# A change to a kernel

A Trainium2 kernel in raw Bass. Each change is traced through the code before it is run; then its result is given, and at the end why.

## The inputs

From the reference program:

~~~python
D_MODEL = 1024
BATCH = 1
SEQ = 256
DEPTH = 1
HEAD_DIM = 64
DIFF_WIDTH = D_MODEL // 2
DIFF_V_DIM = 2 * HEAD_DIM
N_DIFF_HEADS = DIFF_WIDTH // DIFF_V_DIM
MOBA_WIDTH = D_MODEL - DIFF_WIDTH
N_MOBA_HEADS = MOBA_WIDTH // HEAD_DIM
MIX_WIDTH = DIFF_WIDTH + MOBA_WIDTH
DQ_COLS = N_DIFF_HEADS * 2 * HEAD_DIM
DK_COLS = N_DIFF_HEADS * 2 * HEAD_DIM
DV_COLS = N_DIFF_HEADS * DIFF_V_DIM
MQ_COLS = N_MOBA_HEADS * HEAD_DIM
MK_COLS = N_MOBA_HEADS * HEAD_DIM
MV_COLS = N_MOBA_HEADS * HEAD_DIM
IN_WIDTH = DQ_COLS + DK_COLS + DV_COLS + MQ_COLS + MK_COLS + MV_COLS
Q_BLOCK = 128
MOBA_Q_BLOCK = 64
MOBA_BLOCK = 256
MOBA_TOPK = 3
N_BUCKETS = 32
MAX_DISTANCE = 128
N_BIAS_HEADS = N_DIFF_HEADS + N_MOBA_HEADS
N_GROUPS = 4
EXPERTS_PER_GROUP = 8
N_EXPERTS = N_GROUPS * EXPERTS_PER_GROUP
EXPERT_TOPK = 2
EXPERT_FF = D_MODEL // 2
EPS = 1e-6
NEG = -1e30
kernel_name = "hymba_diff_moba_hmoe_block"
_drawn_inputs = setup_inputs
def setup_inputs(seed: int = 0) -> dict:
    key = jax.random.key(seed)
    ks = jax.random.split(key, 24)
    f32 = jnp.float32
    nrm = lambda k, shape, s: jax.random.normal(k, shape, f32) * s
    gain = lambda k, shape: 1.0 + 0.05 * jax.random.normal(k, shape, f32)
    d = D_MODEL
    return {
        "x": nrm(ks[0], (BATCH, SEQ, d), 1.0),
        "c": nrm(ks[1], (BATCH, d), 1.0),
        "w_ada": nrm(ks[2], (DEPTH, d, 6 * d), 0.5 * d ** -0.5),
        "b_ada": nrm(ks[3], (DEPTH, 6 * d), 0.01),
        "pre_mix_gain": gain(ks[4], (DEPTH, d)),
        "post_mix_gain": gain(ks[5], (DEPTH, d)),
        "pre_ffn_gain": gain(ks[6], (DEPTH, d)),
        "post_ffn_gain": gain(ks[7], (DEPTH, d)),
        "w_in": nrm(ks[8], (DEPTH, d, IN_WIDTH), d ** -0.5),
        "lambda_q1": nrm(ks[9], (DEPTH, HEAD_DIM), 0.1),
        "lambda_k1": nrm(ks[10], (DEPTH, HEAD_DIM), 0.1),
        "lambda_q2": nrm(ks[11], (DEPTH, HEAD_DIM), 0.1),
        "lambda_k2": nrm(ks[12], (DEPTH, HEAD_DIM), 0.1),
        "diff_head_gain": gain(ks[13], (DEPTH, DIFF_V_DIM)),
        "w_out": nrm(ks[14], (DEPTH, MIX_WIDTH, d), MIX_WIDTH ** -0.5),
        "rel_bias": nrm(ks[15], (N_BUCKETS, N_BIAS_HEADS), 0.5),
        "w_group": nrm(ks[16], (DEPTH, d, N_GROUPS), d ** -0.5),
        "b_group": nrm(ks[17], (DEPTH, N_GROUPS), 0.01),
        "w_expert": nrm(ks[18], (DEPTH, d, N_EXPERTS), d ** -0.5),
        "b_expert": nrm(ks[19], (DEPTH, N_EXPERTS), 0.01),
        "w_gate": nrm(ks[20], (DEPTH, N_EXPERTS, d, EXPERT_FF), d ** -0.5),
        "w_up": nrm(ks[21], (DEPTH, N_EXPERTS, d, EXPERT_FF), d ** -0.5),
        "w_down": nrm(ks[22], (DEPTH, N_EXPERTS, EXPERT_FF, d), EXPERT_FF ** -0.5),
    }
def setup_inputs(seed=0):
    import zlib
    import numpy as np
    out = dict(_drawn_inputs(seed))
    spreads = {}
    factors = {'post_ffn_gain': 4.15,
     'lambda_q1': 8.0,
     'lambda_k1': 2.767,
     'b_group': 3.262,
     'b_expert': 2.959}
    for name, (base, spread) in spreads.items():
        noise = np.random.default_rng([zlib.crc32(name.encode()), seed]).standard_normal(out[name].shape)
        drawn = base * np.exp(spread * noise) if base else spread * noise
        out[name] = jnp.asarray(drawn.astype(out[name].dtype))
    for name, factor in factors.items():
        out[name] = (out[name] * factor).astype(out[name].dtype)
    return out
~~~

## The kernel

This version passes the check below. Parts that the changes do not touch are left out, as marked.

~~~python
import math
from contextlib import ExitStack
import concourse.bass as bass
from concourse import mybir
P = 128
SEQ, D = 256, 1024
TT = SEQ // P
DC = D // P
HEAD = 64
N_DIFF, N_MOBA = 4, 8
N_BIAS = N_DIFF + N_MOBA
PAIRS = N_DIFF + N_MOBA // 2
N_BUCKETS, MAX_DISTANCE = 32, 128
N_GROUPS, PER_GROUP = 4, 8
N_EXPERTS = N_GROUPS * PER_GROUP
FF = D // 2
FC = FF // P
EPS, NEG = 1e-6, -1e30
# ... lines 19 to 24 stand in the diff
PASSES = SEQ // SLOTS
def prologue_units():
    units = [("ada", 0, k) for k in range(DC)]
    ada2 = [("ada", a, k) for a in (1, 2) for k in range(DC)]
# ... lines 29 to 56 left out
def build(nc, x, c, w_ada, b_ada, pre_mix_gain, post_mix_gain, pre_ffn_gain, post_ffn_gain, w_in,
# ... lines 58 to 62 left out
    with ctx:
        def sb(name, shape, dt=f32, at=ctx):
            return at.enter_context(nc.sbuf_tensor(name, shape, dt))
        def sem(name):
            return ctx.enter_context(nc.semaphore(name))
# ... lines 68 to 73 left out
        Hn = sb("Hn", [P, TT, D])
        G2 = sb("G2", [P, D])
        ident = sb("ident", [P, P])
        ones = sb("ones", [P, P])
        ident16 = sb("ident16", [P, P], bf16)
        stack2 = sb("stack2", [P, SLOTS])
        before = sb("before", [P, P])
# ... lines 81 to 84 left out
        st = sb("st", [P, 64])
        epsb = sb("epsb", [P, 1])
        hgain = sb("hgain", [P, 1])
# ... lines 88 to 98 left out
        hT = sb("hT", [P, DC, SEQ], at=early)
        MOD = sb("MOD", [P, 5 * D], at=early)
        MODG = sb("MODG", [P, D], at=early)
        gain = sb("gain", [P, 3, D], at=early)
        qkT = sb("qkT", [P, 16, SEQ], at=early)
        toe = sb("toe", [P, N_BIAS, SEQ], at=early)
        S = sb("S", [P, 2, 2, 3 * P], at=early)
        PT = sb("PT", [P, 2, 3 * P], at=early)
        tabT = sb("tabT", [N_BIAS, N_BUCKETS], at=early)
        line = sb("line", [N_BIAS, 3 * P], at=early)
        flip = sb("flip", [P, P], at=early)
# ... lines 110 to 116 stand in the diff
        GU = sb("GU", [P, 2 * FF])
        SG = sb("SG", [P, FC * SLOTS])
        HID = sb("HID", [P, FC, SLOTS])
        HT = sb("HT", [P, FC, 2, SLOTS], f32r)
        YH = sb("YH", [P, D], f32r)
        YL = sb("YL", [P, D], f32r)
        OH = sb("OH", [P, 2, TT, 2 * SLOTS], bf16)
        OG = sb("OG", [P, 2, TT, 2 * SLOTS])
        ST = sb("ST", [P, 2, SEQ], f32r)
# ... lines 126 to 145 stand in the diff
        hi_ready, lo_ready, split_used = sem("hi_ready"), sem("lo_ready"), sem("split_used")
        onehot_ready, prep_mm, gather_mm, scatT_ready, xt_ready = (
            sem(n) for n in ("onehot_ready", "prep_mm", "gather_mm", "scatT_ready", "xt_ready"))
        gu_read, gt_mm, silu_ready, hid_step, hid_ready = (
            sem(n) for n in ("gu_read", "gt_mm", "silu_ready", "hid_step", "hid_ready"))
        zero_ready, acc_zero, xh_ready, part_ready, rest_ready, h3_ready = (
            sem(n) for n in ("zero_ready", "acc_zero", "xh_ready", "part_ready", "rest_ready", "h3_ready"))
# ... lines 153 to 158 stand in the diff
                pair(i)
        def all_passes(eng, one_pass):
            one_pass(0)
            most = eng.value_load(maxcnt[0:1, 0:1], min_val=0, max_val=SEQ)
            for p in range(1, PASSES):
                with eng.If(most > SLOTS * p):
# ... lines 165 to 181 left out
        def _(sp):
            def load(n, source):
                k = source.shape[1]
                sp.dma_start(W[slot_of(n)][:].rearrange("p (k f) -> p k f", k=k), source).then_inc(unit_in[slot_of(n)], 16)
            def wait_reader(n):
                kind, a, b = UNITS[n]
# ... lines 188 to 199 stand in the diff
                    load(n, w_in[0].rearrange("(h k p) n -> h p k n", h=2, p=P)[b][:, :, a * 512:(a + 1) * 512])
                else:
                    load(n, w_out[0].rearrange("(h k p) n -> h p k n", h=4, p=P)[a])
# ... lines 203 to 217 left out
            for p in range(1, PASSES):
                with sp.If(most > SLOTS * p):
                    stream(p)
            out_v = out[0].rearrange("(t p) d -> p t d", p=P)
            for t in range(TT):
                sp.wait_ge(final_row, t + 1)
                sp.dma_start(out_v[:, t, :], Hn[:, t, :]).then_inc(stored, 16)
# ... lines 225 to 232 stand in the diff
            nc.gpsimd.affine_select(out=ident[:], in_=ones[:], compare_op=ALU.is_equal, fill=0.0, base=0,
                                    pattern=[[-1, P]], channel_multiplier=1).then_inc(consts, 1)
            nc.gpsimd.affine_select(out=flip[:], in_=ones[:], compare_op=ALU.is_equal, fill=0.0, base=1 - P,
                                    pattern=[[1, P]], channel_multiplier=1).then_inc(consts, 1)
            nc.gpsimd.affine_select(out=before[:], in_=ones[:], compare_op=ALU.is_gt, fill=0.0, base=0,
                                    pattern=[[1, P]], channel_multiplier=-1).then_inc(consts, 1)
            nc.gpsimd.iota(slot_no[:], pattern=[[0, 2], [1, SLOTS]], base=0, channel_multiplier=0,
# ... lines 240 to 248 stand in the diff
            spread = buckets()
            for lo, hi, b in spread:
                nc.gpsimd.tensor_scalar(line[:, 255 - hi:256 - lo], ones[0:N_BIAS, 0:1].to_broadcast([N_BIAS, hi - lo + 1]),
                                        tabT[:, b:b + 1], None, ALU.mult).then_inc(table_set, 1)
            pool.wait_ge(table_set, len(spread))
# ... lines 254 to 259 stand in the diff
                pool.wait_ge(cur_ready, m)
                if not isinstance(n, int) or n:
                    pool.wait_ge(onehot_ready, n * (2 * TT))
# ... lines 263 to 286 left out
        def _(act):
            def broadcast(row, n):
# ... lines 289 to 302 stand in the diff
                act.dma_start(wr[:, :, 0:N_GROUPS], w_group[0].rearrange("(k p) n -> p k n", p=P)).then_inc(router_in, 16)
                act.dma_start(wr[:, :, N_GROUPS:], w_expert[0].rearrange("(k p) n -> p k n", p=P)).then_inc(router_in, 16)
                act.dma_start(brow[:, 0:N_GROUPS], b_group).then_inc(router_in, 16)
                act.dma_start(brow[:, N_GROUPS:], b_expert).then_inc(router_in, 16)
            act.wait_ge(c_in, 16)
            nc.scalar.activation(cS[:], cT[:], ACT.Silu).then_inc(c_silu, 1)
            def root_mean(n, source, squares):
                nc.scalar.activation(squares, source, ACT.Square, accum_out=st[:, n:n + 1]).then_inc(stat_sq, 1)
                act.wait_ge(stat_sq, n + 1)
                nc.scalar.activation(st[:, n:n + 1], st[:, n:n + 1], ACT.Sqrt, bias=epsb[:], scale=1.0 / D).then_inc(stat_std, 1)
            act.wait_ge(x_in, 16)
# ... lines 314 to 341 stand in the diff
                    for t, cols in ((0, slice(0, P)), (1, slice(P, 3 * P))):
                        col = 16 + 8 * (g % 2) + 2 * t + m
# ... lines 344 to 375 stand in the diff
                        act.wait_ge(rest_ready, t + 1)
                    nc.scalar.copy(H3[:, part, t, :], Hn[:, t, :]).then_inc(part_ready, 1)
            act.wait_ge(group_sub, 1)
            nc.scalar.activation(rt[:, 0, :, 0:N_GROUPS], rt[:, 0, :, 0:N_GROUPS], ACT.Exp).then_inc(group_exp, 1)
            act.wait_ge(pair_sub, 1)
            nc.scalar.activation(st[:, 44:46], st[:, 44:46], ACT.Exp).then_inc(pair_exp, 1)
            act.wait_ge(pos_mm, 1)
            def one_pass(p):
# ... lines 384 to 427 left out
                end = N_EXPERTS * (p + 1)
# ... lines 429 to 437 left out
        def _(dve):
            steps = [0]
            def link(ins):
                steps[0] += 1
                ins.then_inc(dve_step, 1)
                dve.wait_ge(dve_step, steps[0])
            def ada(n):
                _, a, k = ADA_ORDER[n]
                at = UNIT_AT[ADA_ORDER[n]]
                dve.wait_ge(unit_in[slot_of(at)], 16 * uses_of(at))
                if n:
                    dve.wait_ge(ada_used, n)
                if a < 2:
                    m = MOD[:, a * UW:(a + 1) * UW]
                    nc.vector.scalar_tensor_tensor(m, W[slot_of(at)][:, :], cS[:, k:k + 1], m,
                                                   ALU.mult, ALU.add).then_inc(ada_used, 1)
                else:
                    link(nc.vector.scalar_tensor_tensor(MOD[:, 4 * D:5 * D], W[slot_of(at)][:, 0:D], cS[:, k:k + 1],
# ... lines 456 to 464 stand in the diff
                dve.wait_ge(stat_std, n + 1)
                nc.vector.reciprocal(st[:, 48 + n:49 + n], st[:, n:n + 1]).then_inc(stat_inv, 1)
            def modulate(t, scale, shift, n):
                dve.wait_ge(stat_inv, n + 1)
                link(nc.vector.scalar_tensor_tensor(Hn[:, t, :], X[:, t, :], st[:, 48 + n:49 + n], scale, ALU.mult, ALU.mult))
                nc.vector.tensor_tensor(Hn[:, t, :], Hn[:, t, :], shift, ALU.add).then_inc(h_ready, 1)
            inverse(0)
            inverse(1)
            dve.wait_ge(gain_in, 64)
            dve.wait_ge(mod_mm, 1)
            link(nc.vector.scalar_tensor_tensor(MOD[:, D:2 * D], PS[:, 2:4, :].rearrange("p b f -> p (b f)"), 1.0, gain[:, 0, :],
                                                ALU.add, ALU.mult))
# ... lines 477 to 484 stand in the diff
            dve.wait_ge(lam_exp, 1)
            link(nc.vector.tensor_tensor(st[:, 12:13], st[:, 11:12], st[:, 10:11], ALU.subtract))
# ... lines 487 to 505 stand in the diff
                        bias = toe[:, g:g + 1, j].to_broadcast([P, 2, j.stop - j.start])
# ... lines 507 to 513 stand in the diff
                                            negate=True).then_inc(negmax, 1)
            def probabilities(g):
                dve.wait_ge(exp_ready, 4 * (g + 1))
                s0 = 16 + 8 * (g % 2)
                inv = 32 + 4 * (g % 2)
                link(nc.vector.reciprocal(st[:, inv:inv + 4], st[:, s0 + 4:s0 + 8]))
                if g < N_DIFF:
                    for t in range(2):
                        link(nc.vector.tensor_tensor(st[:, 40 + t:41 + t], st[:, inv + 2 * t + 1:inv + 2 * t + 2], st[:, 13:14], ALU.mult))
                for t, cols in ((0, slice(0, P)), (1, slice(P, 3 * P))):
                    for m in range(2):
                        e = S[:, g % 2, m, cols]
                        r = st[:, inv + 2 * t + m:inv + 2 * t + m + 1]
                        if g < N_DIFF and m == 1:
                            r = st[:, 40 + t:41 + t]
                        ins = nc.vector.tensor_scalar(e, e, r, None, ALU.mult)
                        if g >= N_DIFF:
                            ins.then_inc(prob_ready, 1)
                        elif m == 1:
                            link(ins)
                    if g < N_DIFF:
# ... lines 535 to 552 stand in the diff
                inverse(4 + t)
                modulate(t, MOD[:, 4 * D:5 * D], MOD[:, 3 * D:4 * D], 4 + t)
# ... lines 555 to 655 left out
            for t in range(TT):
                inverse(6 + t)
                dve.wait_ge(stat_inv, 7 + t)
                link(nc.vector.scalar_tensor_tensor(Hn[:, t, :], ACC[:, t, :], st[:, 54 + t:55 + t], G2[:], ALU.mult, ALU.mult))
                nc.vector.tensor_tensor(Hn[:, t, :], Hn[:, t, :], X[:, t, :], ALU.add).then_inc(final_row, 1)
        @block.tensor
        def _(pe):
# ... lines 663 to 673 stand in the diff
                last.then_inc(mod_mm, 1)
# ... lines 675 to 681 stand in the diff
                    pe.wait_ge(h_ready, first_h + t + 1)
                    for half in range(2):
                        for k in range(4):
                            last = nc.tensor.transpose(PS[:, bank + 2 * t + half, k * P:(k + 1) * P],
                                                       Hn[:, t, (4 * half + k) * P:(4 * half + k + 1) * P], ident[:])
# ... lines 687 to 728 stand in the diff
            def transpose_probabilities(g):
                pe.wait_ge(prob_ready, 4 * (g + 1))
                if g:
                    pe.wait_ge(pt_ready, g)
                for m in range(1 if g < N_DIFF else 2):
                    for n in range(3):
                        last = nc.tensor.transpose(PS[:, 4 + m, n * P:(n + 1) * P], S[:, g % 2, m, n * P:(n + 1) * P], ident[:])
# ... lines 736 to 744 stand in the diff
                    jobs = []
                    for m in range(2):
                        c0 = 512 + (2 * (g - N_DIFF) + m) * HEAD
                        jobs.append((m, slice(64 * m, 64 * m + 64), Hn[:, 0, c0:c0 + HEAD], Hn[:, 1, c0:c0 + HEAD]))
                for m, rows, v0, v1 in jobs:
# ... lines 750 to 785 stand in the diff
                lg = PS[:, 0, t * 36:(t + 1) * 36]
                for k in range(DC):
                    nc.tensor.matmul(lg, hT[:, k, t * P:(t + 1) * P], wr[:, k, :], start=(k == 0), stop=False)
                last = nc.tensor.matmul(lg, ones[0:1, :], brow[0:1, :], start=False, stop=True)
            last.then_inc(logit_mm, 1)
# ... lines 791 to 800 left out
            for b in range(4):
                last = nc.tensor.matmul(PS[:, 4 + b, :], ones[:], GU[:, 0:512], start=True, stop=True)
            last.then_inc(acc_zero, 1)
            pe.wait_ge(h3_ready, TT)
            def one_pass(p):
                def gather(n, buf, turn):
# ... lines 807 to 809 left out
                    for k in range(DC):
                        for t in range(TT):
                            for part in range(3):
                                last = nc.tensor.matmul(PS[:, 2, k * SLOTS:(k + 1) * SLOTS], H3[:, part, t, k * P:(k + 1) * P],
# ... lines 814 to 816 left out
                def transpose_gate_up(n):
                    pe.wait_ge(gu_read, n + 1)
                    for q in range(2 * FC):
                        last = nc.tensor.matmul(PS[:, 0, q * SLOTS:(q + 1) * SLOTS], GU[:, q * P:(q + 1) * P], stack2[:],
                                                start=True, stop=True)
                    last.then_inc(gt_mm, 1)
                def prepare(buf):
                    for t in range(TT):
                        nc.tensor.transpose(PS[:, 1, :].bitcast(bf16)[:, t * P:(t + 1) * P], OH[:, buf, t, :], ident16[:])
                    for t in range(TT):
                        last = nc.tensor.matmul(PS[:, 1, SEQ:SEQ + 1], OG[:, buf, t, :], ones[:, 0:1],
                                                start=(t == 0), stop=(t == TT - 1))
                    last.then_inc(prep_mm, 1)
                def scatter(n, buf):
                    pe.wait_ge(yl_ready, n + 1)
                    for t in range(TT):
                        for half in range(2):
                            for y in (YH, YL):
                                last = nc.tensor.matmul(PS[:, 4 + 2 * t + half, :], ST[:, buf, t * P:(t + 1) * P],
# ... lines 836 to 838 left out
                def unit(n, at, outs):
                    for high in (True, False):
                        pe.wait_ge(hi_ready if high else lo_ready, n + 1)
                        w = WH[:, at % SPLITS, :] if high else WL[ring_slot(0, at)][:]
                        for q in range(4):
                            bank, lhsT, begin, end = outs(q, high)
# ... lines 845 to 904 left out
~~~

## The check

Each version is built for the chip and then run in the instruction-level simulator with its race detector on. The run must end, and the outputs must be finite and agree with the reference within bounds. A version can fail by a data race, a semaphore race, a deadlock, NaN or inf, wrong values, a read of memory that it has not written, or a refusal by the build. The simulator fills memory that was never written with NaN and refuses most reads of bytes that still belong to an earlier tile.

## Change 1, to the kernel above

~~~diff
--- before.py
+++ after.py
@@ -19,6 +19,7 @@
 LAMBDA_INIT = 0.8 - 0.6 * math.exp(-0.3 * 0)
 UW = 2048
 RING = 12
+AHEAD = 4
 UPE = 6
 SPLITS = 4
 SLOTS = 64
@@ -110,7 +111,7 @@
         lams = PT[:, 0, 0:4 * HEAD].rearrange("p (n d) -> p n d", n=4)
         early.close()
         sq = MOD[:, 0:D]
-        rs = MOD[:, D:2 * D]
+        diag = MOD[:, D:2 * D].rearrange("p (n q) -> p n q", n=N_DIFF * TT)
         WH = sb("WH", [P, SPLITS, UW], f32r)
         H3 = sb("H3", [P, 3, TT, D], bf16)
         XT = sb("XT", [P, DC, 2, SLOTS], f32r)
@@ -126,20 +127,22 @@
         gcol = sb("gcol", [P, 2])
         junk = W[0][:, 0:D]
         PS = ctx.enter_context(nc.psum_tensor("PS", [P, 8, 512], f32))
+        OUT = PS[:, 0:4, :].rearrange("p (t n) f -> p t (n f)", t=TT)
         ACC = PS[:, 4:8, :].rearrange("p (t n) f -> p t (n f)", t=TT)
         line_dram = nc.dram_tensor("line_dram", [N_BIAS, 3 * P], f32).ap()
         unit_in = [sem(f"unit_in{s}") for s in range(RING)]
         ada_used, win_used = sem("ada_used"), sem("win_used")
         c_in, x_in, ada_b_in, gain_in, tab_in, lam_in = (sem(n) for n in ("c_in", "x_in", "ada_b_in", "gain_in", "tab_in", "lam_in"))
         router_in, hgain_in, line_out, toe_in = (sem(n) for n in ("router_in", "hgain_in", "line_out", "toe_in"))
-        mod_zero, consts, table_set, pool_step = (sem(n) for n in ("mod_zero", "consts", "table_set", "pool_step"))
+        mod_zero, rest_zero, consts, table_set, pool_step = (sem(n) for n in ("mod_zero", "rest_zero", "consts", "table_set", "pool_step"))
         c_silu, toe_mm, toe_ready, mod_mm, mod_row = (sem(n) for n in ("c_silu", "toe_mm", "toe_ready", "mod_mm", "mod_row"))
         stat_sq, stat_std, stat_inv = sem("stat_sq"), sem("stat_std"), sem("stat_inv")
         h_ready, hT_mm, hT_ready = sem("h_ready"), sem("hT_mm"), sem("hT_ready")
         proj_ready, lam_sum, lam_exp, lam_ready = (sem(n) for n in ("proj_ready", "lam_sum", "lam_exp", "lam_ready"))
         score_mm, score_read, negmax, exp_ready, prob_ready = (sem(n) for n in ("score_mm", "score_read", "negmax", "exp_ready", "prob_ready"))
         pt_mm, pt_ready, pv_mm, y_ready = (sem(n) for n in ("pt_mm", "pt_ready", "pv_mm", "y_ready"))
-        sq_mm, rms_ready, ydiff_ready = sem("sq_mm"), sem("rms_ready"), sem("ydiff_ready")
+        sq_mm, rms_ready, inv_rms, diag_ready, rms_mm, ydiff_ready = (
+            sem(n) for n in ("sq_mm", "rms_ready", "inv_rms", "diag_ready", "rms_mm", "ydiff_ready"))
         out_mm, x2_ready, logit_mm, dve_step = (sem(n) for n in ("out_mm", "x2_ready", "logit_mm", "dve_step"))
         group_sub, group_exp, pair_sub, pair_exp = (sem(n) for n in ("group_sub", "group_exp", "pair_sub", "pair_exp"))
         routed, pos_mm, placed = (sem(n) for n in ("routed", "pos_mm", "placed"))
@@ -153,6 +156,10 @@
         yh_ready, yl_ready, scat_mm = sem("yh_ready"), sem("yl_ready"), sem("scat_mm")
         cur_ready, pass_shift, final_row, stored = sem("cur_ready"), sem("pass_shift"), sem("final_row"), sem("stored")
         block = ctx.enter_context(nc.Block())
+        def projection_bank(b, half):
+            return 2 * (b % 2) + half if b < 3 else half
+        def value_bank(g):
+            return 6 + g % 2 if g < N_DIFF else 6
         def by_pairs(eng, pair):
             pair(0)
             with eng.Fori(1, N_EXPERTS // 2) as i:
@@ -188,12 +195,14 @@
                 if kind == "ada":
                     sp.wait_ge(ada_used, ADA_ORDER.index(UNITS[n]) + 1)
                 elif kind == "win":
-                    sp.wait_ge(win_used, a + 1)
+                    sp.wait_ge(win_used, 2 * (a + 1))
                 else:
                     sp.wait_ge(out_mm, TT)
             for n, (kind, a, b) in enumerate(UNITS):
                 if n >= RING:
                     wait_reader(n - RING)
+                elif n >= AHEAD:
+                    sp.wait_ge(unit_in[n - AHEAD], 16)
                 if kind == "ada":
                     load(n, w_ada[0, b * P:(b + 1) * P, a * UW:(a + 1) * UW].rearrange("p (k f) -> p k f", k=1))
                 elif kind == "win":
@@ -225,8 +234,6 @@
             sp.wait_ge(stored, 16 * TT)
         @block.gpsimd
         def _(pool):
-            nc.gpsimd.memset(MOD[:], 0.0).then_inc(mod_zero, 1)
-            nc.gpsimd.memset(MODG[:], 0.0).then_inc(mod_zero, 1)
             nc.gpsimd.memset(ones[:], 1.0).then_inc(pool_step, 1)
             nc.gpsimd.memset(epsb[:], EPS).then_inc(consts, 1)
             pool.wait_ge(pool_step, 1)
@@ -240,9 +247,6 @@
                            allow_small_or_imprecise_dtypes=True).then_inc(consts, 1)
             nc.gpsimd.iota(num32[:], pattern=[[0, TT], [1, N_EXPERTS]], base=-64, channel_multiplier=0,
                            allow_small_or_imprecise_dtypes=True).then_inc(consts, 1)
-            pool.wait_ge(consts, 2)
-            nc.gpsimd.tensor_copy(ident16[:], ident[:]).then_inc(consts, 1)
-            nc.gpsimd.tensor_tensor(stack2[:], ident[:, 0:SLOTS], ident[:, SLOTS:P], ALU.add).then_inc(consts, 1)
             nc.gpsimd.memset(line[:], NEG).then_inc(pool_step, 1)
             pool.wait_ge(pool_step, 2)
             pool.wait_ge(tab_in, 16)
@@ -254,6 +258,16 @@
             pool.dma_start(line_dram, line[:]).then_inc(line_out, 16)
             pool.wait_ge(line_out, 16)
             pool.dma_start(toe[:], bass.AP(line_dram.tensor, 0, [[1, P], [3 * P, N_BIAS], [1, SEQ]])).then_inc(toe_in, 16)
+            pool.wait_ge(consts, 2)
+            nc.gpsimd.tensor_copy(ident16[:], ident[:]).then_inc(consts, 1)
+            nc.gpsimd.tensor_tensor(stack2[:], ident[:, 0:SLOTS], ident[:, SLOTS:P], ALU.add).then_inc(consts, 1)
+            nc.gpsimd.memset(MOD[:, 2 * D:5 * D], 0.0).then_inc(rest_zero, 1)
+            nc.gpsimd.memset(MODG[:], 0.0).then_inc(rest_zero, 1)
+            pool.wait_ge(inv_rms, 1)
+            n = N_DIFF * TT
+            nc.gpsimd.tensor_tensor(diag, ident[:].rearrange("p (o q) -> p o q", o=1).to_broadcast([P, n, P]),
+                                    st[:, 56:56 + n].rearrange("p (n o) -> p n o", o=1).to_broadcast([P, n, P]),
+                                    ALU.mult).then_inc(diag_ready, 1)
             def column(e, buf):
                 nc.gpsimd.tensor_copy(cur[:, buf, :, :], PG[:, bass.ds(e, 1), :, :].rearrange("p e a t -> p (e a) t")).then_inc(cur_ready, 1)
             def prepare(e, buf, m, n):
@@ -289,14 +303,16 @@
                 return bass.AP(row.tensor, row.offset, [[0, P], [1, n]])
             with nc.allow_non_contiguous_dma(reason="small columns"):
                 act.dma_start(cT[:], c.rearrange("b (k p) -> p (b k)", p=P)).then_inc(c_in, 16)
+                act.dma_start(tabT[:], rel_bias.rearrange("b h -> h b")).then_inc(tab_in, 16)
+                act.wait_ge(mod_zero, 1)
+                act.dma_start(MOD[0:1, 0:2 * D], b_ada[:, 0:2 * D]).then_inc(ada_b_in, 16)
                 act.dma_start(X[:], x[0].rearrange("(t p) d -> p t d", p=P)).then_inc(x_in, 16)
-                act.dma_start(tabT[:], rel_bias.rearrange("b h -> h b")).then_inc(tab_in, 16)
-                act.wait_ge(mod_zero, 2)
-                act.dma_start(MOD[0:1, :], b_ada[:, 0:5 * D]).then_inc(ada_b_in, 16)
-                act.dma_start(MODG[0:1, :], b_ada[:, 5 * D:6 * D]).then_inc(ada_b_in, 16)
                 for n, row in enumerate((pre_mix_gain, post_mix_gain, pre_ffn_gain)):
                     act.dma_start(gain[:, n, :], broadcast(row, D)).then_inc(gain_in, 16)
                 act.dma_start(G2[:], broadcast(post_ffn_gain, D)).then_inc(gain_in, 16)
+                act.wait_ge(rest_zero, 2)
+                act.dma_start(MOD[0:1, 2 * D:5 * D], b_ada[:, 2 * D:5 * D]).then_inc(ada_b_in, 16)
+                act.dma_start(MODG[0:1, :], b_ada[:, 5 * D:6 * D]).then_inc(ada_b_in, 16)
                 for n, row in enumerate((lambda_q1, lambda_q2, lambda_k1, lambda_k2)):
                     act.dma_start(lams[:, n, :], broadcast(row, HEAD)).then_inc(lam_in, 16)
                 act.dma_start(hgain[:], diff_head_gain.rearrange("l d -> d l")).then_inc(hgain_in, 16)
@@ -314,28 +330,25 @@
             act.wait_ge(consts, 1)
             for t in range(TT):
                 root_mean(t, X[:, t, :], Hn[:, t, :])
-            for b in range(6):
-                act.wait_ge(toe_mm, b + 1)
-                nc.scalar.copy(toe[:, 2 * b:2 * b + 2, :], PS[:, b, :].rearrange("p (h j) -> p h j", h=2)).then_inc(toe_ready, 1)
             act.wait_ge(mod_mm, 1)
             nc.scalar.copy(MOD[:, 0:D], PS[:, 0:2, :].rearrange("p b f -> p (b f)")).then_inc(mod_row, 1)
             for g in range(4):
                 act.wait_ge(hT_mm, g + 1)
                 nc.scalar.copy(hT[:, 4 * (g % 2):4 * (g % 2) + 4, (g // 2) * P:(g // 2 + 1) * P],
                                PS[:, 4 + g, :].rearrange("p (k t) -> p k t", k=4)).then_inc(hT_ready, 1)
-            for b in range(6):
-                act.wait_ge(win_used, b + 1)
-                two = PS[:, 2 * (b % 2):2 * (b % 2) + 2, :]
+            def projection(half):
+                b, h = half // 2, half % 2
+                act.wait_ge(win_used, half + 1)
+                bank = PS[:, projection_bank(b, h), :]
                 if b in (2, 5):
-                    nc.scalar.copy(Hn[:, :, (b // 3) * 512:(b // 3) * 512 + 512], two).then_inc(proj_ready, 1)
+                    nc.scalar.copy(Hn[:, h, (b // 3) * 512:(b // 3) * 512 + 512], bank).then_inc(proj_ready, 1)
                 else:
-                    chunk = {0: 0, 1: 4, 3: 8, 4: 12}[b]
-                    nc.scalar.mul(qkT[:, chunk:chunk + 4, :], two.rearrange("p b (s t) -> p (b s) t", t=SEQ),
+                    chunk = {0: 0, 1: 4, 3: 8, 4: 12}[b] + 2 * h
+                    nc.scalar.mul(qkT[:, chunk:chunk + 2, :], bank.rearrange("p (s t) -> p s t", t=SEQ),
                                   HEAD ** -0.5 if b in (0, 3) else 1.0).then_inc(proj_ready, 1)
-            act.wait_ge(mod_mm, 2)
-            nc.scalar.copy(MOD[:, 3 * D:4 * D], PS[:, 6:8, :].rearrange("p b f -> p (b f)")).then_inc(mod_row, 1)
-            act.wait_ge(lam_sum, 1)
-            nc.scalar.activation(st[:, 10:12], st[:, 8:10], ACT.Exp).then_inc(lam_exp, 1)
+            def bias_matrix(b):
+                act.wait_ge(toe_mm, b + 1)
+                nc.scalar.copy(toe[:, 2 * b:2 * b + 2, :], PS[:, 4 + b % 4, :].rearrange("p (h j) -> p h j", h=2)).then_inc(toe_ready, 1)
             def exps(g):
                 act.wait_ge(negmax, 2 * (g + 1))
                 for m in range(2):
@@ -344,32 +357,63 @@
                         nc.scalar.activation(S[:, g % 2, m, cols], S[:, g % 2, m, cols], ACT.Exp,
                                              bias=st[:, col:col + 1],
                                              accum_out=st[:, col + 4:col + 5]).then_inc(exp_ready, 1)
-            exps(0)
-            for g in range(PAIRS):
-                if g + 1 < PAIRS:
-                    exps(g + 1)
+            def transposed(g):
                 act.wait_ge(pt_mm, g + 1)
                 if g:
                     act.wait_ge(pv_mm, g)
                 maps = 1 if g < N_DIFF else 2
                 nc.scalar.copy(PT[:, 0:maps, :], PS[:, 4:4 + maps, 0:3 * P]).then_inc(pt_ready, 1)
+            def outputs(g):
                 act.wait_ge(pv_mm, g + 1)
-                nc.scalar.copy(hT[:, g, :], PS[:, 6 + g % 2, 0:SEQ]).then_inc(y_ready, 1)
+                y = PS[:, value_bank(g), 0:SEQ]
+                nc.scalar.copy(hT[:, g, :], y).then_inc(y_ready, 1)
                 if g < N_DIFF:
-                    nc.scalar.activation(sq[:, g * SEQ:(g + 1) * SEQ], PS[:, 6 + g % 2, 0:SEQ], ACT.Square).then_inc(y_ready, 1)
-            act.wait_ge(sq_mm, 1)
-            nc.scalar.activation(rs, PS[:, 0:2, :].rearrange("p b f -> p (b f)"), ACT.Sqrt, bias=epsb[:],
-                                 scale=1.0 / (2 * HEAD)).then_inc(rms_ready, 1)
-            act.wait_ge(out_mm, TT)
-            for t in range(TT):
-                root_mean(2 + t, ACC[:, t, :], Hn[:, t, :])
+                    nc.scalar.activation(sq[:, g * SEQ:(g + 1) * SEQ], y, ACT.Square).then_inc(y_ready, 1)
+            act.wait_ge(lam_sum, 1)
+            nc.scalar.activation(st[:, 10:12], st[:, 8:10], ACT.Exp).then_inc(lam_exp, 1)
+            projection(0)
+            projection(1)
+            for b in range(4):
+                bias_matrix(b)
+            projection(2)
+            projection(3)
+            for b in (4, 5):
+                bias_matrix(b)
+            projection(4)
+            projection(5)
+            exps(0)
+            for j in range(6):
+                projection(6 + j)
+                if j < N_DIFF:
+                    transposed(j)
+                if 1 <= j <= N_DIFF:
+                    outputs(j - 1)
+                if j < N_DIFF - 1:
+                    exps(j + 1)
+                if j == 4:
+                    exps(4)
+            for g in range(N_DIFF, PAIRS):
+                transposed(g)
+                if g + 1 < PAIRS:
+                    exps(g + 1)
+                if g == 4:
+                    act.wait_ge(sq_mm, 1)
+                    nc.scalar.activation(st[:, 56:64], PS[:, 7, 0:N_DIFF * TT], ACT.Sqrt, bias=epsb[:],
+                                         scale=1.0 / (2 * HEAD)).then_inc(rms_ready, 1)
+                if g == 5:
+                    act.wait_ge(mod_mm, 3)
+                    nc.scalar.copy(MOD[:, 3 * D:4 * D], PS[:, 0:2, :].rearrange("p b f -> p (b f)")).then_inc(mod_row, 1)
+                outputs(g)
+            for t in range(TT):
+                act.wait_ge(out_mm, t + 1)
+                root_mean(2 + t, OUT[:, t, :], Hn[:, t, :])
             for t in range(TT):
                 act.wait_ge(x2_ready, t + 1)
                 root_mean(4 + t, X[:, t, :], Hn[:, t, :])
             for g in range(4):
                 act.wait_ge(hT_mm, 4 + g + 1)
                 nc.scalar.copy(hT[:, 4 * (g % 2):4 * (g % 2) + 4, (g // 2) * P:(g // 2 + 1) * P],
-                               PS[:, g, :].rearrange("p (k t) -> p k t", k=4)).then_inc(hT_ready, 1)
+                               PS[:, 4 + g, :].rearrange("p (k t) -> p k t", k=4)).then_inc(hT_ready, 1)
             for part in range(2):
                 for t in range(TT):
                     if part:
@@ -456,9 +500,9 @@
                                                         MOD[:, 4 * D:5 * D], ALU.mult, ALU.add))
                     nc.vector.scalar_tensor_tensor(MODG[:], W[slot_of(at)][:, D:2 * D], cS[:, k:k + 1],
                                                    MODG[:], ALU.mult, ALU.add).then_inc(ada_used, 1)
+            nc.vector.memset(MOD[:, 0:2 * D], 0.0).then_inc(mod_zero, 1)
             dve.wait_ge(c_silu, 1)
-            dve.wait_ge(ada_b_in, 32)
-            dve.wait_ge(mod_zero, 2)
+            dve.wait_ge(ada_b_in, 16)
             for n in range(DC):
                 ada(n)
             def inverse(n):
@@ -477,8 +521,6 @@
             dve.wait_ge(mod_row, 1)
             for t in range(TT):
                 modulate(t, MOD[:, D:2 * D], MOD[:, 0:D], t)
-            for n in range(DC, 3 * DC):
-                ada(n)
             dve.wait_ge(lam_in, 64)
             link(nc.vector.tensor_tensor(lams[:, 0:2, :], lams[:, 0:2, :], lams[:, 2:4, :], ALU.mult))
             nc.vector.tensor_reduce(st[:, 8:10], lams[:, 0:2, :], AX.X, ALU.add).then_inc(lam_sum, 1)
@@ -487,19 +529,14 @@
             link(nc.vector.tensor_scalar(st[:, 13:14], st[:, 12:13], -LAMBDA_INIT, None, ALU.add))
             dve.wait_ge(hgain_in, 16)
             link(nc.vector.tensor_scalar(hgain[:], hgain[:], 1.0 - LAMBDA_INIT, None, ALU.mult))
-            dve.wait_ge(mod_mm, 2)
-            nc.vector.tensor_tensor(MOD[:, 2 * D:3 * D], PS[:, 4:6, :].rearrange("p b f -> p (b f)"), gain[:, 1, :],
-                                    ALU.mult).then_inc(mod_row, 1)
-            dve.wait_ge(mod_mm, 3)
-            nc.vector.scalar_tensor_tensor(MOD[:, 4 * D:5 * D], PS[:, 0:2, :].rearrange("p b f -> p (b f)"), 1.0, gain[:, 2, :],
-                                           ALU.add, ALU.mult).then_inc(mod_row, 1)
-            nc.vector.tensor_tensor(G2[:], PS[:, 2:4, :].rearrange("p b f -> p (b f)"), G2[:], ALU.mult).then_inc(mod_row, 1)
+            dve.wait_ge(ada_b_in, 48)
+            for n in range(DC, 17):
+                ada(n)
             dve.wait_ge(toe_ready, 6)
             def scores(g):
                 if g >= 2:
                     dve.wait_ge(pt_mm, g - 1)
                 dve.wait_ge(score_mm, g + 1)
-                b = 2 * (g % 2)
                 s0 = 16 + 8 * (g % 2)
                 for t, cols, j in ((0, slice(0, P), slice(P, 2 * P)), (1, slice(P, 3 * P), slice(0, 2 * P))):
                     if g < N_DIFF:
@@ -507,7 +544,7 @@
                     else:
                         h = N_DIFF + 2 * (g - N_DIFF)
                         bias = toe[:, h:h + 2, j]
-                    nc.vector.tensor_tensor(S[:, g % 2, :, cols], PS[:, b:b + 2, cols], bias, ALU.add).then_inc(score_read, 1)
+                    nc.vector.tensor_tensor(S[:, g % 2, :, cols], PS[:, 2:4, cols], bias, ALU.add).then_inc(score_read, 1)
                 for t, cols in ((0, slice(0, P)), (1, slice(P, 3 * P))):
                     dve.wait_ge(score_read, 2 * g + 1 + t)
                     nc.vector.tensor_reduce(st[:, s0 + 2 * t:s0 + 2 * t + 2], S[:, g % 2, :, cols], AX.X, ALU.max,
@@ -535,18 +572,41 @@
                         nc.vector.tensor_tensor(S[:, g % 2, 0, cols], S[:, g % 2, 0, cols], S[:, g % 2, 1, cols],
                                                 ALU.add).then_inc(prob_ready, 2)
             scores(0)
-            for g in range(PAIRS):
-                if g + 1 < PAIRS:
-                    scores(g + 1)
+            ada(17)
+            probabilities(0)
+            for g in range(1, 5):
+                if g == 1:
+                    ada(18)
+                scores(g)
+                ada(18 + g)
                 probabilities(g)
+            scores(5)
             dve.wait_ge(rms_ready, 1)
-            link(nc.vector.reciprocal(rs, rs))
-            yd = hT[:, 0:N_DIFF, :].rearrange("p h t -> p (h t)")
-            nc.vector.scalar_tensor_tensor(yd, yd, hgain[:], rs, ALU.mult, ALU.mult).then_inc(ydiff_ready, 1)
+            nc.vector.reciprocal(st[:, 56:64], st[:, 56:64]).then_inc(inv_rms, 1)
+            dve.wait_ge(mod_mm, 2)
+            nc.vector.tensor_tensor(MOD[:, 2 * D:3 * D], PS[:, 0:2, :].rearrange("p b f -> p (b f)"), gain[:, 1, :],
+                                    ALU.mult).then_inc(mod_row, 1)
+            probabilities(5)
+            ada(23)
+            def scale_diff(half):
+                dve.wait_ge(rms_mm, half + 1)
+                yd = hT[:, 2 * half:2 * half + 2, :].rearrange("p h t -> p (h t)")
+                nc.vector.scalar_tensor_tensor(yd, yd, hgain[:], PS[:, 7, :], ALU.mult, ALU.mult).then_inc(ydiff_ready, 1)
+            scores(6)
+            scale_diff(0)
+            probabilities(6)
+            scores(7)
+            dve.wait_ge(mod_mm, 4)
+            nc.vector.scalar_tensor_tensor(MOD[:, 4 * D:5 * D], PS[:, 0:2, :].rearrange("p b f -> p (b f)"), 1.0, gain[:, 2, :],
+                                           ALU.add, ALU.mult).then_inc(mod_row, 1)
+            scale_diff(1)
+            probabilities(7)
+            dve.wait_ge(mod_mm, 5)
+            nc.vector.tensor_tensor(G2[:], PS[:, 0:2, :].rearrange("p b f -> p (b f)"), G2[:], ALU.mult).then_inc(mod_row, 1)
             for t in range(TT):
                 inverse(2 + t)
                 dve.wait_ge(stat_inv, 3 + t)
-                link(nc.vector.scalar_tensor_tensor(Hn[:, t, :], ACC[:, t, :], st[:, 50 + t:51 + t], MOD[:, 2 * D:3 * D],
+                link(nc.vector.scalar_tensor_tensor(Hn[:, t, :], OUT[:, t, :], st[:, 50 + t:51 + t], MOD[:, 2 * D:3 * D],
                                                     ALU.mult, ALU.mult))
                 nc.vector.tensor_tensor(X[:, t, :], X[:, t, :], Hn[:, t, :], ALU.add).then_inc(x2_ready, 1)
             for t in range(TT):
@@ -663,11 +723,7 @@
             def arrived(unit):
                 at = UNIT_AT[unit]
                 pe.wait_ge(unit_in[slot_of(at)], 16 * uses_of(at))
-            pe.wait_ge(consts, 8)
-            pe.wait_ge(toe_in, 16)
-            for b in range(6):
-                nc.tensor.matmul(PS[:, b, :], flip[:], toe[:, 2 * b:2 * b + 2, :].rearrange("p h j -> p (h j)"),
-                                 start=True, stop=True).then_inc(toe_mm, 1)
+            pe.wait_ge(consts, 6)
             def sum_rows(parts, first_bank):
                 for b, part in enumerate(parts):
                     last = nc.tensor.matmul(PS[:, first_bank + b, :], ones[:], part, start=True, stop=True)
@@ -675,7 +731,6 @@
             def mod_parts(a):
                 return [MOD[:, a * D + 512 * b:a * D + 512 * b + 512] for b in range(2)]
             pe.wait_ge(ada_used, DC)
-            pe.wait_ge(toe_ready, 6)
             sum_rows(mod_parts(0) + mod_parts(1), 0)
             def transpose_h(first_h, bank):
                 for t in range(TT):
@@ -687,42 +742,43 @@
                         last.then_inc(hT_mm, 1)
             transpose_h(0, 4)
             pe.wait_ge(hT_ready, 4)
-            for b in range(6):
+            def projection(b, half):
                 arrived(("win", b, 0))
                 arrived(("win", b, 1))
                 if b >= 2:
-                    pe.wait_ge(proj_ready, b - 1)
+                    pe.wait_ge(proj_ready, 2 * (b - (2 if b == 2 else 1)) + half + 1)
                 w = [W[slot_of(UNIT_AT["win", b, k // 4])][:, (k % 4) * 512:(k % 4 + 1) * 512] for k in range(DC)]
-                bank = 2 * (b % 2)
+                bank = projection_bank(b, half)
                 if b in (2, 5):
-                    for t in range(TT):
+                    for k in range(DC):
+                        last = nc.tensor.matmul(PS[:, bank, :], hT[:, k, half * P:(half + 1) * P], w[k],
+                                                start=(k == 0), stop=(k == DC - 1))
+                else:
+                    for s in range(2):
+                        c0 = (2 * half + s) * P
                         for k in range(DC):
-                            last = nc.tensor.matmul(PS[:, bank + t, :], hT[:, k, t * P:(t + 1) * P], w[k],
-                                                    start=(k == 0), stop=(k == DC - 1))
-                else:
-                    for s in range(4):
-                        for k in range(DC):
-                            last = nc.tensor.matmul(PS[:, bank + s // 2, (s % 2) * SEQ:(s % 2 + 1) * SEQ],
-                                                    w[k][:, s * P:(s + 1) * P], hT[:, k, :],
+                            last = nc.tensor.matmul(PS[:, bank, s * SEQ:(s + 1) * SEQ], w[k][:, c0:c0 + P], hT[:, k, :],
                                                     start=(k == 0), stop=(k == DC - 1))
                 last.then_inc(win_used, 1)
-            pe.wait_ge(ada_used, 3 * DC)
-            sum_rows(mod_parts(2) + mod_parts(3), 4)
-            pe.wait_ge(proj_ready, 6)
-            sum_rows(mod_parts(4) + [MODG[:, 0:512], MODG[:, 512:1024]], 0)
+            def flip_bias(b):
+                if b == 0:
+                    pe.wait_ge(toe_in, 16)
+                if b >= 4:
+                    pe.wait_ge(toe_ready, b - 3)
+                nc.tensor.matmul(PS[:, 4 + b % 4, :], flip[:], toe[:, 2 * b:2 * b + 2, :].rearrange("p h j -> p (h j)"),
+                                 start=True, stop=True).then_inc(toe_mm, 1)
             def score(g):
                 if g < N_DIFF:
                     q, k = g, 4 + g
                 else:
                     q, k = 8 + g - N_DIFF, 12 + g - N_DIFF
-                if g == 0:
-                    pe.wait_ge(mod_row, 5)
-                if g >= 2:
-                    pe.wait_ge(score_read, 2 * (g - 1))
+                pe.wait_ge(proj_ready, 4 if g < N_DIFF else 10)
+                if g:
+                    pe.wait_ge(score_read, 2 * g)
                 for t in range(TT):
                     for m in range(2):
                         half = slice(64 * m, 64 * m + 64)
-                        last = nc.tensor.matmul(PS[:, 2 * (g % 2) + m, (0 if t == 0 else P):(P if t == 0 else 3 * P)],
+                        last = nc.tensor.matmul(PS[:, 2 + m, (0 if t == 0 else P):(P if t == 0 else 3 * P)],
                                                 qkT[half, q, t * P:(t + 1) * P], qkT[half, k, 0:(t + 1) * P],
                                                 start=True, stop=True)
                 last.then_inc(score_mm, 1)
@@ -736,9 +792,13 @@
                 last.then_inc(pt_mm, 1)
             def weigh_values(g):
                 pe.wait_ge(pt_ready, g + 1)
-                if g >= 2:
-                    pe.wait_ge(y_ready, 2 * (g - 1) if g - 2 < N_DIFF else 2 * N_DIFF + g - 1 - N_DIFF)
-                bank = 6 + g % 2
+                if 2 <= g < N_DIFF:
+                    pe.wait_ge(y_ready, 2 * (g - 1))
+                if g == N_DIFF:
+                    pe.wait_ge(proj_ready, 12)
+                if g > N_DIFF:
+                    pe.wait_ge(y_ready, N_DIFF + g)
+                bank = value_bank(g)
                 if g < N_DIFF:
                     jobs = [(0, slice(0, P), Hn[:, 0, g * P:(g + 1) * P], Hn[:, 1, g * P:(g + 1) * P])]
                 else:
@@ -750,36 +810,80 @@
                     nc.tensor.matmul(PS[rows, bank, 0:SEQ], v0, PT[:, m, 0:SEQ], start=True, stop=False)
                     last = nc.tensor.matmul(PS[rows, bank, P:SEQ], v1, PT[:, m, SEQ:3 * P], start=False, stop=True)
                 last.then_inc(pv_mm, 1)
+            def sum_part(a):
+                pe.wait_ge(ada_used, DC * (a // 2 + 1))
+                if a == 2:
+                    pe.wait_ge(proj_ready, 12)
+                else:
+                    pe.wait_ge(mod_row, a - 1)
+                sum_rows([MODG[:, 0:512], MODG[:, 512:1024]] if a == 5 else mod_parts(a), 0)
+            def spread_inverse(half):
+                if half == 0:
+                    pe.wait_ge(diag_ready, 1)
+                else:
+                    pe.wait_ge(ydiff_ready, half)
+                nc.tensor.matmul(PS[:, 7, :], ones[:], diag[:, 4 * half:4 * half + 4, :].rearrange("p n q -> p (n q)"),
+                                 start=True, stop=True).then_inc(rms_mm, 1)
+            projection(0, 0)
+            projection(0, 1)
+            for b in range(4):
+                flip_bias(b)
+            projection(1, 0)
+            projection(1, 1)
+            for b in (4, 5):
+                flip_bias(b)
+            projection(2, 0)
+            projection(2, 1)
             score(0)
-            score(1)
-            for g in range(PAIRS):
-                transpose_probabilities(g)
-                if g + 2 < PAIRS:
-                    score(g + 2)
-                weigh_values(g)
-            pe.wait_ge(y_ready, 2 * N_DIFF + PAIRS - N_DIFF)
-            pe.wait_ge(score_read, 2 * PAIRS)
-            for b in range(2):
-                last = nc.tensor.matmul(PS[:, b, :], ones[:], sq[:, 512 * b:512 * b + 512], start=True, stop=True)
+            for j in range(6):
+                projection(3 + j // 2, j % 2)
+                if j < N_DIFF - 1:
+                    score(j + 1)
+                if j == 4:
+                    score(4)
+                if j < N_DIFF:
+                    transpose_probabilities(j)
+                if 1 <= j <= N_DIFF:
+                    weigh_values(j - 1)
+            transpose_probabilities(4)
+            score(5)
+            pe.wait_ge(y_ready, 2 * N_DIFF)
+            for n in range(N_DIFF * TT):
+                last = nc.tensor.matmul(PS[:, 7, n:n + 1], sq[:, n * P:(n + 1) * P], ones[:, 0:1], start=True, stop=True)
             last.then_inc(sq_mm, 1)
-            order = [4, 5, 6, 7, 0, 1, 2, 3]
-            for k in order:
-                if k == 4:
-                    arrived(("wout", 2, 0))
-                if k == 6:
-                    arrived(("wout", 3, 0))
-                if k == 0:
-                    pe.wait_ge(ydiff_ready, 1)
-                    arrived(("wout", 0, 0))
-                if k == 2:
-                    arrived(("wout", 1, 0))
-                for t in range(TT):
+            sum_part(2)
+            weigh_values(4)
+            transpose_probabilities(5)
+            score(6)
+            sum_part(3)
+            spread_inverse(0)
+            weigh_values(5)
+            transpose_probabilities(6)
+            score(7)
+            sum_part(4)
+            spread_inverse(1)
+            weigh_values(6)
+            transpose_probabilities(7)
+            sum_part(5)
+            def project_out(t, rows, begin, end):
+                for k in rows:
+                    arrived(("wout", k // 2, 0))
                     for half in range(2):
                         wo = W[slot_of(UNIT_AT["wout", k // 2, 0])][:, (k % 2) * D + half * 512:(k % 2) * D + half * 512 + 512]
-                        last = nc.tensor.matmul(PS[:, 4 + 2 * t + half, :], hT[:, k, t * P:(t + 1) * P], wo,
-                                                start=(k == order[0]), stop=(k == order[-1]))
-            last.then_inc(out_mm, TT)
-            transpose_h(2, 0)
+                        last = nc.tensor.matmul(PS[:, 2 * t + half, :], hT[:, k, t * P:(t + 1) * P], wo,
+                                                start=(begin and k == rows[0]), stop=(end and k == rows[-1]))
+                if end:
+                    last.then_inc(out_mm, 1)
+            pe.wait_ge(ydiff_ready, 2)
+            pe.wait_ge(score_read, 2 * PAIRS)
+            project_out(1, [0, 1, 2, 3], True, False)
+            weigh_values(7)
+            pe.wait_ge(mod_row, 5)
+            project_out(0, [0, 1, 2, 3], True, False)
+            pe.wait_ge(y_ready, N_DIFF + PAIRS)
+            project_out(0, [4, 5, 6, 7], False, True)
+            project_out(1, [4, 5, 6, 7], False, True)
+            transpose_h(2, 4)
             pe.wait_ge(hT_ready, 8)
             pe.wait_ge(router_in, 64)
             for t in range(TT):
~~~

### Trace

1. The hunks in order.
 - AHEAD=4 is added. `rs` becomes `diag` (MOD[:, D:2D] as [P, 8, 128]), and `OUT` is PS banks 0-3.
 - New semaphores are rest_zero, inv_rms, diag_ready and rms_mm. New helpers are projection_bank and value_bank.
 - SP: the win reader waits `2 * (a + 1)`; units 4 to 11 wait on unit_in[n-4].
 - Pool: the MOD memsets shrink to 2D:5D and MODG and move later, on rest_zero; ident16 and stack2 move later; Pool builds diag.
 - ACT: the b_ada load is split into 0:2D and 2D:5D, with MODG third, all on ada_b_in. Projections go by halves, toe copies use banks 4-7, and attention is interleaved.
 - DVE: memset of MOD[0:2D]; `ada_b_in` waits of 16 and then 48; ada 8..23 spread out; per-half rms scaling; OUT in place of ACC.
 - PE: consts wait of 6, flip_bias in 4+b%4, score in banks 2-3, sum_part in banks 0-1, output projection in banks 0-3, transpose_h(2, 4).

2. SP throttle. For n=4 the wait is unit_in[0]>=16, and for n=11 unit_in[7]>=16. Each slot below RING has had one load by then, so 16 is its whole count. The ring order of UNITS past the first lines is left out, so the reader chain cannot be fully traced. For win unit a=0 the count is 2, the two halves of projection 0, which matches `last.then_inc(win_used, 1)` per half.

3. Constants. Pool's shown consts increments are epsb, ident, flip, before, slot_no and num32, which is 6; ident16 and stack2 make 8. Can PE use ident16 or stack2 after waiting only for 6? Both are issued on Pool before diag, and PE waits `diag_ready` 1 in spread_inverse(0). Each Pool core handles instructions in turn, and an instruction completes only when every core is done, so diag's completion follows theirs. Closed.

4. Zeroing of MOD. DVE memsets MOD[:, 0:2D] and increments mod_zero; ACT waits mod_zero 1 before the row DMA into MOD[0:1, 0:2D]. Pool zeroes 2D:5D and MODG, and ACT waits rest_zero 2 before the other two DMAs. Writes are ordered behind zeroes, and the three destinations are disjoint.

5. The ada_b_in counts. Three DMAs each add 16: A into MOD[0:1, 0:2D], B into MOD[0:1, 2D:5D], C into MODG[0:1]. DVE runs
 `dve.wait_ge(c_silu, 1)`, `dve.wait_ge(ada_b_in, 16)`, then ada(0), which reads and rewrites MOD[:, 0:2D].
 Does 16 mean that A has landed? That needs B and C to be issued only after A completes or after DVE's wait. Between A and B, ACT issues the X, gain and G2 loads and then `act.wait_ge(rest_zero, 2)`. rest_zero comes from Pool, whose printed waits before it are pool_step, tab_in, table_set, line_out and consts; none waits for A.
 Nor does DVE's wait come first. The silu stands after all the ACT DMAs: `nc.scalar.activation(cS[:], cT[:], ACT.Silu).then_inc(c_silu, 1)`. DVE passes c_silu only once B and C are already issued, so all three may contribute to the count when the wait of 16 is evaluated.

6. Could queue order rescue it? The Trainium skill's DMA page says completion is not FIFO per issuing engine, that a DMA's increments come per SDMA engine, and that two DMAs in flight on one semaphore let an early wait pass before the first has landed. All three share ACT's queue, so issue order gives no completion order. The wait of 16 can be met by a mixture of their increments, with A's bias row still on its way. The old code waited 32 for two DMAs, a full total. The later `dve.wait_ge(ada_b_in, 48)` is a full total too, but comes after ada(0..7). The DMA waits gain_in 64, lam_in 64, router_in 64 and x_in 16 are full totals. The finding stands: a semaphore race at DVE's first ada, with an unordered access to MOD[0:1, 0:2D] behind it.

7. Projection and toe banks. projection(2,0) waits proj_ready 1, and (2,1) waits 2: banks 0 and 1 emptied of b=0. (3,0) waits 5, (4,0) waits 7, (5,1) waits 10; each names the previous user of its bank. flip_bias(4) into bank 4 waits toe_ready 1, and (5) waits 2. The first flips use banks 4-7 after hT_ready 4. No collision.

8. Attention, first trips. score(0) waits proj_ready 4, so banks 2-3 are emptied of b=1. ACT does exps(0), projection(6), transposed(0), exps(1); at j=1 projection(7), transposed(1), which waits pt_mm 2 and pv_mm 1. PE at j=1 does score(2), transpose(1), weigh(0), so both arrive. DVE scores(2) waits pt_mm 1, which PE gives at j=0. weigh(2) waits y_ready 2 and weigh(3) waits 4, matching outputs 0 and 1 with two increments each.

9. Attention, middle and end. At j=4 score(4) waits proj_ready 10, which ACT gives at j=3. After the loop transpose(4), score(5), then y_ready 8, sq_mm and sum_part(2). ACT at g=4 runs exps(5) before waiting sq_mm, and score(5) precedes sq_mm on PE, so no cycle. weigh(5), (6), (7) wait y_ready 9, 10, 11 and the end waits 12, as one increment per later pair gives. For g=7, transpose needs prob_ready 32 and DVE's probabilities(7) follows scale_diff(1), whose spread_inverse(1) precedes weigh(6). No deadlock among the printed waits.

10. mod_row has two incrementing engines. Is it a second semaphore race? ACT gives 1, DVE gives 2 after mod_mm 2; sum_part(3) waits 2 before mod_mm 3, so ACT's 3 follows; sum_part(4) waits 3 and sum_part(5) waits 4. Each increment is chained to the one before. Closed.

11. RMS path. The sq columns n = 2g+t give PS[token, n] in bank 7, whose last reader is covered by y_ready 8. ACT writes st[:, 56:64], inside st's 64 columns and past 48+7. Pool multiplies ident by st, all in SBUF; diag occupies 8*128 = 1024 columns. ones^T times diag spreads the inverse along q, and hT[:, 0:2, :] flattens to the same 512 columns. The second spread waits ydiff_ready 1 before reusing bank 7. Values agree.

12. Output. Banks 2-3 are written after score_read 16, and banks 0-1 after mod_row 5. Partial groups sit in separate banks, so weigh_values(7) in bank 6 does not disturb them. out_mm rises 1, 2, and ACT waits t+1. transpose_h(2, 4) follows h_ready, after banks 4-6 were drained. This closes.

13. Forecast. The space, bank and attention chains close as far as printed. The fault met first is step 5: ada_b_in>=16 with three unordered 16-increments able to meet it, reached before ada(0). It exists on every schedule as a missing order, though the values might still come out right when A lands early. A semaphore race report is the expected first failure; a data race on MOD[0:1, 0:2D] would be the same fault under another name. Passing would require the checker to take ACT's queue as completing in order.

Verdict before the run: it fails with a semaphore race (chance of passing: 15 in 100).

### Result

The version failed with a semaphore race.

~~~text
SemaphoreRace: DVE (I-1850) waits for semaphore $116 ada_b_in >= 16, which can be met by Activation (I-917) (incremented it to 16) and also by Activation (I-925) (incremented it to 48): on hardware the wait may pass after either.
~~~

## Trying a fix

Step 5 found it: DVE's `ada_b_in >= 16` can be met by the row load that the message counts to 16 or by the one counted to 48. Step 5's C is likely that later load. Let the later two loads follow A's completion; one ACT wait supplies that.

~~~diff
--- before.py
+++ after.py
@@ -312,4 +312,5 @@
                 act.dma_start(G2[:], broadcast(post_ffn_gain, D)).then_inc(gain_in, 16)
                 act.wait_ge(rest_zero, 2)
+                act.wait_ge(ada_b_in, 16)
                 act.dma_start(MOD[0:1, 2 * D:5 * D], b_ada[:, 2 * D:5 * D]).then_inc(ada_b_in, 16)
                 act.dma_start(MODG[0:1, :], b_ada[:, 5 * D:6 * D]).then_inc(ada_b_in, 16)
~~~

Both later increments now follow the counted one, and A needs only `mod_zero`, so no cycle arises. A hidden fault probably shows next: ACT's `outputs(0)` writes `hT[:, 0, :]` after `pv_mm` 1, while PE still has projections 4 and 5 to read from all of `hT`. A data race or wrong values there weighs heavily against a pass. Chance of passing: 7 in 100.

The patched version failed with a data race.

~~~text
RaceCondition: Single-core race (core 0)
WRITE(hT) without proper synchronization with prior op READ(hT) which is PE instruction #167, but this WRITE is only synchronized with PE instructions through #158.
Prior Instruction I-3028 :  PE Matmult out=[dt.float32@PS_set+256:[[4096, 128], [1, 256]]] in=[dt.float32@hT_set:[[2048, 128], [1, 256]], dt.float32@W4_set+128:[[2048, 128], [1, 128]]] start_tensor_calc=True stop_tensor_calc=False tile_size=(128, 128) tile_position=(0, 0) 
Current Instruction I-1002 : ACT TensorCopy wait:S[pv_mm]>=1 out=[dt.float32@hT_set:[[2048, 128], [1, 256]]] in=[dt.float32@PS_set+3072:[[4096, 128], [1, 256]]]  update:S[y_ready]++1
~~~

### A second try, on top of the first

The first fault is gone; one it hid shows. ACT's `outputs(0)` writes `hT[:, 0, :]` from bank 6 after `pv_mm >= 1`, which covers PE through #158, the end of `weigh_values(0)`. `projection(4, 0)` follows: #159 to #166 are its eight k at `s` 0, and #167 opens `s` 1 on `hT[:, 0, :]`. Change 1 interleaved projections with attention, yet kept one buffer for both. More waiting cannot help: `outputs(1)` to `outputs(3)` also precede projections, and score order ties them together. The four outputs need another home. `qkT[:, g, :]` is free: `score(g)`, its only reader, precedes `pv_mm` g + 1. `scale_diff` can then move the scaled rows into `hT`, after `rms_mm`, which PE raises after all projections. Pairs from 4 on write `hT` after them already.

~~~diff
--- before.py
+++ after.py
@@ -368,5 +368,6 @@
                 act.wait_ge(pv_mm, g + 1)
                 y = PS[:, value_bank(g), 0:SEQ]
-                nc.scalar.copy(hT[:, g, :], y).then_inc(y_ready, 1)
+                kept = qkT if g < N_DIFF else hT
+                nc.scalar.copy(kept[:, g, :], y).then_inc(y_ready, 1)
                 if g < N_DIFF:
                     nc.scalar.activation(sq[:, g * SEQ:(g + 1) * SEQ], y, ACT.Square).then_inc(y_ready, 1)
@@ -593,5 +594,6 @@
                 dve.wait_ge(rms_mm, half + 1)
                 yd = hT[:, 2 * half:2 * half + 2, :].rearrange("p h t -> p (h t)")
-                nc.vector.scalar_tensor_tensor(yd, yd, hgain[:], PS[:, 7, :], ALU.mult, ALU.mult).then_inc(ydiff_ready, 1)
+                raw = qkT[:, 2 * half:2 * half + 2, :].rearrange("p h t -> p (h t)")
+                nc.vector.scalar_tensor_tensor(yd, raw, hgain[:], PS[:, 7, :], ALU.mult, ALU.mult).then_inc(ydiff_ready, 1)
             scores(6)
             scale_diff(0)
~~~

`hT` stays whole until the last projection, and `project_out` still waits `ydiff_ready` 2. Counts and space are unchanged. `raw` is ordered behind ACT's copies through `rms_ready`. The remaining risks are later tensors that reuse the bytes of `qkT`, whose writers are partly left out, and a third fault in the long reordering, such as the unprinted unit order. The printed chains otherwise close, so a pass is more likely than not. Chance of passing: 76 in 100.

The patched version passed the check.

The pass confirms both repairs together; the patched version was not run on a chip. The patch cures both faults and gives up one overlap: B, C and ACT's later loads now wait for A to land. A correction to "score order ties them together": holding `outputs` back fails because `weigh_values(2)` at j=3 waits `y_ready` 2 before PE issues `projection(5, 0)` at j=4. That the bytes of `qkT` are reused safely rested on left-out lines.

## Why change 1 failed

A wait for a count proves that the DMAs it counts have landed only if every increment that it does not count is ordered after that wait or after the counted ones. The Trainium skill's DMA page gives the chip's side: DMAs of one issuing engine do not complete in FIFO order, and two in flight on one semaphore let an early wait pass. Before the change the wait asked for 32, the full total.

The second rule is that a buffer may be overwritten only after its last read of the old value. Before the change PE issued all projections ahead of the first `weigh_values`, so `pv_mm` covered those reads. Interleaving removed that cover.

On a chip the first fault could let `ada(0)` read `MOD` row 0 before A lands, and A could then overwrite the partial sum (not run).

The trace in hindsight. Steps 5 and 6 decided the first fault; their counts hold.

One claim is false. Step 13 says "attention chains close as far as printed", but steps 8 and 9 never tested `hT`. PE gives `pv_mm` 1 at j=1, and the projections from j=2 on still read every `hT[:, k, :]`. The second run reported that race. The patched version avoids it by keeping the four differential outputs in `qkT` until `scale_diff`.

Step 2's doubt about the left-out unit order remained open until the pass. Step 13's "Passing would require the checker to take ACT's queue as completing in order" is borne out: the checker does not take it so.

To carry over. When one DMA load is split and the pieces keep one semaphore, check that each wait asks for the total of all pieces that can be in flight, or that each piece it does not count is ordered after the wait or after the counted ones. When loops are interleaved, check each reused buffer for readers that now run after its new writer.
